# A change to a kernel

A Trainium2 kernel in Tile for eight cores. Each change is traced through the code before it is run; then its result is given, and at the end why.

## The inputs

From the reference program:

~~~python
D_MODEL = 1024
BATCH = 1
SEQ = 512
DEPTH = 2
A_HEADS = 4
A_KDIM = 128
A_VDIM = 128
A_CHUNK = 64
B_GROUPS = 4
B_GDIM = 128
B_CHUNK = 128
C_QHEADS = 8
C_KVHEADS = 2
C_HDIM = 64
C_WINDOW = 128
C_BLOCK = 128
ROPE_THETA = 500000.0
ROPE_DIM = C_HDIM // 4
N_BRANCH = 3
D_FF = 4 * D_MODEL
EPS = 1e-6
A_KW = A_HEADS * A_KDIM
A_VW = A_HEADS * A_VDIM
B_W = B_GROUPS * B_GDIM
C_QW = C_QHEADS * C_HDIM
C_KVW = C_KVHEADS * C_HDIM
BRANCH_W = A_VW
SPLIT_SIZES = (A_KW, A_VW, A_KW, A_KW, A_VW, B_W, B_W, C_QW, C_KVW, C_KVW, N_BRANCH * D_MODEL)
D_IN = sum(SPLIT_SIZES)
kernel_name = 'hybrid_hgrn2_gmlp_swa_encoder'
_drawn_inputs = setup_float32
def setup_float32(seed: int = 0) -> dict:
    key = jax.random.key(0)
    ks = jax.random.split(key, 14)
    f32 = jnp.float32
    def nrm(k, shape, scale):
        return jax.random.normal(k, shape, f32) * scale
    return {
        'x': nrm(ks[0], (BATCH, SEQ, D_MODEL), 1.0),
        'w_in': nrm(ks[1], (DEPTH, D_MODEL, D_IN), D_MODEL ** -0.5),
        'ln1': 1.0 + nrm(ks[2], (DEPTH, D_MODEL), 0.02),
        'lb_logits': nrm(ks[3], (DEPTH, 2, A_KW), 0.5),
        'a_norm': 1.0 + nrm(ks[4], (DEPTH, A_VDIM), 0.02),
        'w_s': nrm(ks[5], (DEPTH, B_GROUPS, B_CHUNK, B_CHUNK), B_CHUNK ** -0.5),
        'b_s': 1.0 + nrm(ks[6], (DEPTH, B_GROUPS, B_CHUNK), 0.1),
        'sink': nrm(ks[7], (DEPTH, C_QHEADS), 0.5),
        'w_br': nrm(ks[8], (DEPTH, N_BRANCH, BRANCH_W, D_MODEL), BRANCH_W ** -0.5),
        'w_out': nrm(ks[9], (DEPTH, D_MODEL, D_MODEL), D_MODEL ** -0.5),
        'ln2': 1.0 + nrm(ks[10], (DEPTH, D_MODEL), 0.02),
        'w_up': nrm(ks[11], (DEPTH, D_MODEL, D_FF), D_MODEL ** -0.5),
        'w_down': nrm(ks[12], (DEPTH, D_FF, D_MODEL), D_FF ** -0.5),
        'final_norm': 1.0 + nrm(ks[13], (D_MODEL,), 0.02),
    }
def setup_float32(seed=0):
    import zlib
    import numpy as np
    out = dict(_drawn_inputs(seed))
    spreads = {}
    factors = {}
    for name, (base, spread) in spreads.items():
        noise = np.random.default_rng([zlib.crc32(name.encode()), seed]).standard_normal(out[name].shape)
        drawn = base * np.exp(spread * noise) if base else spread * noise
        out[name] = jnp.asarray(drawn.astype(out[name].dtype))
    for name, factor in factors.items():
        out[name] = (out[name] * factor).astype(out[name].dtype)
    return out
def setup_inputs():
    return {k: jnp.asarray(v).astype(jnp.bfloat16) for k, v in setup_float32(0).items()}
~~~

## The kernel

This version passes the check below. Parts that the changes do not touch are left out, as marked.

~~~python
import ml_dtypes
import numpy as np
from concourse import bass, mybir
A = mybir.AluOpType
F = mybir.ActivationFunctionType
X = mybir.AxisListType.X
BF = mybir.dt.bfloat16
F32 = mybir.dt.float32
U16 = mybir.dt.uint16
I32 = mybir.dt.int32
GROUPS = [list(range(8))]
EPS = 1e-6
# ... lines 13 to 25 left out
    ident = np.eye(128)
    perm = np.zeros((128, 128))
# ... lines 28 to 31 left out
    ones = np.ones((128, 128))
# ... lines 33 to 61 left out
def kernel(tc, ins, outs):
    nc = tc.nc
    V, S, T, G = nc.vector, nc.scalar, nc.tensor, nc.gpsimd
# ... lines 65 to 69 left out
    par = (pid % 2) * 64
# ... lines 71 to 75 left out
    ):
        def psum(name, main=False):
            return pp.tile([128, 512], F32, name=name, tag="main" if main else "side", bufs=5 if main else 3)
        def psum_bf(name, main=False):
            return pp.tile([128, 1024], BF, name=name, tag="main" if main else "side", bufs=5 if main else 3)
        def mm(out, lhsT, rhs, first, last, **kw):
            return T.matmul(out, lhsT=lhsT, rhs=rhs, start=first, stop=last, skip_group_check=True, **kw)
# ... lines 83 to 85 left out
        def after(inst, *earlier):
            for one in earlier:
                if one is not None:
                    tc.add_manual_dep(inst.ins, one.ins.name, SYNC, reason="pace")
# ... lines 90 to 95 left out
            def add(self, out, in_):
                self.todo.append((out, in_))
            def pump(self, n=None, anchor=None):
                n = len(self.todo) if n is None else n
                for _ in range(min(n, len(self.todo))):
                    prev = self.done[-self.depth] if len(self.done) >= self.depth else None
                    self.done.append(ld(*self.todo.pop(0), prev, anchor))
# ... lines 103 to 108 left out
        ident, ones, perm = cst[:, 0:128], cst[:, 128:256], cst[:, 256:384]
        m_prev, m_next = cst[:, 384:512], cst[:, 512:640]
        MX, MY, MU, MW = [[cst[:, 640 + 256 * n + 128 * d : 768 + 256 * n + 128 * d] for d in range(2)] for n in range(4)]
# ... lines 112 to 122 left out
        W = []
# ... lines 124 to 139 left out
        def in_parts(l):
            w, src = W[l], w_in[l]
            h, kv, p64 = (pid // 2) * 128, (pid // 4) * 64, pid * 64
            def part(dst, off, n):
                return dst, src[:, :, bass.ds(off, n)]
            return dict(
                f=[part(w["f"][:, :, 0:64], 1024 + p64, 64), part(w["f"][:, :, 64:128], 1536 + p64, 64)],
                c=[part(w["c"][:, :, 0:64], 3584 + p64, 64), part(w["c"][:, :, 64:128], 4096 + kv, 64)],
                tm=[
                    part(w["tm"][:, :, 0:128], 512 + h, 128),
                    part(w["tm"][:, :, 128:192], 4224 + kv, 64),
# ... lines 151 to 162 stand in the diff
        def o_parts(l):
            src = ins["w_out"][l].rearrange("(k p) n -> p k n", p=128)
            return [(W[l]["o"][:, k, :], src[:, k, :]) for k in range(8)]
        def up_parts(l):
            src = ins["w_up"][l].rearrange("(k p) n -> p k n", p=128)
            return [(W[l]["up"][:, k : k + 2, :], src[:, k : k + 2, :]) for k in range(0, 8, 2)]
        def dn_parts(l):
# ... lines 170 to 176 stand in the diff
        V.memset(eps[:, 0:1], EPS)
        V.memset(eps[:, 1:2], 40.0)
        forty = eps[:, 1:2]
        def rstd_exp(out, ss, scale, p=128):
            S.activation(out=out, in_=ss, func=F.Ln, scale=scale, bias=eps[0:p, 0:1])
            S.activation(out=out, in_=out, func=F.Exp, scale=-0.5)
        xT = sp.tile([128, 8, 64], F32, name="xT0", tag="xT", bufs=2)
# ... lines 184 to 190 left out
        S.copy(out=vec[:], in_=t[:, 0:NR])
        lnw = vec[:, 0:40].rearrange("p (w k) -> p w k", k=8)
        class Spread:
            def __init__(self, name, which, pieces):
                self.which, self.n, self.c = which, 8 // pieces, 0
                self.xn = sp.tile([128, 8, 512], BF, name="xn_" + name, tag="xn")
                self.rsb = sp.tile([128, 512], F32, name="rsb_" + name, tag="rsb")
# ... lines 198 to 204 stand in the diff
                c, sl = self.c, slice(self.n * self.c, self.n * self.c + self.n)
                self.last = V.tensor_tensor(out=self.xw[:, sl], in0=x_[:, sl], in1=bc(lnw[:, self.which, sl], 64), op=A.mult)
                dst = self.xn[:, sl]
# ... lines 208 to 228 stand in the diff
        ld(cst[:, 256:NC], c_packed[:, 256:NC])
        m_diag = cp.tile([128, 512], U16, name="m_diag")
        ld(m_diag[:], c_diag[:, :])
        rp = cp.tile([128, 1024], F32, name="rp")
        for one in parts["gz"]:
# ... lines 234 to 240 left out
        for one in parts["g"] + br_parts(0) + o_parts(0) + up_parts(0) + dn_parts(0):
            early.add(*one)
        early.pump()
        loads = early
# ... lines 245 to 248 left out
        zz = zeros("zz", [128, 128])
        vpad = zeros("vpad", [128, 4, 128])
        ybp = zeros("ybp", [128, 4, 128])
        st = zeros("st", [128, 8, 128])
        qo, ko = zeros("qo", [128, 512]), zeros("ko", [128, 512])
# ... lines 254 to 260 stand in the diff
        lb, noml = sm[:, 4:5], sm[:, 6:7]
        V.tensor_tensor(out=lb, in0=vec[:, 40:41], in1=vec[:, 41:42], op=A.subtract)
        V.tensor_scalar(out=lb, in0=lb, scalar1=80.0, scalar2=None, op0=A.min)
        S.activation(out=lb, in_=lb, func=F.Exp)
        V.tensor_scalar(out=lb, in0=lb, scalar1=1.0, scalar2=None, op0=A.add)
        V.reciprocal(out=lb, in_=lb)
        V.tensor_scalar(out=noml, in0=lb, scalar1=1.0, scalar2=None, op0=A.subtract)
        dlb = cp.tile([128, 128], F32, name="dlb")
        V.tensor_scalar(out=dlb[:], in0=ident, scalar1=lb, scalar2=None, op0=A.mult)
# ... lines 270 to 272 left out
        S.copy(out=lbB[:], in_=p[:, 0:128])
        wsT = []
        for l in range(2):
            wt = cp.tile([128, 128], BF, name=f"wsT{l}")
            t = psum_bf("wst")
            T.transpose(t[:, 0:128], W[l]["ws"][:], ident)
            S.copy(out=wt[:], in_=t[:, 0:128])
            wsT.append(wt)
        def sigmoid(out, z, tmp):
            V.tensor_scalar(out=tmp, in0=z, scalar1=-40.0, scalar2=None, op0=A.max)
# ... lines 283 to 351 stand in the diff
                    for d in range(2):
# ... lines 353 to 399 stand in the diff
            pd = [psum("pdf", True), psum("pdb", True)]
            for b in range(8):
                i, j = b // 2, b % 2
# ... lines 403 to 429 stand in the diff
                o_ = poA[j][:, 64 * i : 64 * i + 64]
                tk = slice(64 * j, 64 * j + 64)
# ... lines 432 to 449 stand in the diff
                    mm(p[:, 0:128], ident, m_prev, False, n == 3)
# ... lines 451 to 581 stand in the diff
            po = psum("pout")
            with tc.collective(replica_groups=GROUPS, shared_outs=[xa[:]], sems=4) as cc:
                for c in range(4):
                    sl = slice(2 * c, 2 * c + 2)
                    for j in range(2 * c, 2 * c + 2):
                        for k in range(8):
                            mm(po[:, 64 * j : 64 * j + 64], w["o"][:, k, 128 * j : 128 * j + 128], mT[:, k, :], k == 0, k == 7)
                    V.tensor_tensor(out=x2[:, sl], in0=po[:, 128 * c : 128 * c + 128].rearrange("p (j f) -> p j f", j=2), in1=xT[:, sl], op=A.add)
                    V.tensor_tensor(out=xh[:, sl], in0=x2[:, sl], in1=bc(lnw[:, 2 + l, sl], 64), op=A.mult)
                    n = cc.remote_dma_broadcast_einops(
# ... lines 592 to 625 stand in the diff
                for c in range(4):
                    dsend = sp.tile([128, 8, 2, 64], BF, name=f"ds{c}", tag="gtmp", bufs=2)
                    for jj in range(2):
                        j = 2 * c + jj
                        p = psum("pdn")
# ... lines 631 to 633 left out
                    n = cc.remote_dma_broadcast_einops(rda[:, c], dsend[:].rearrange("p s j f -> p s (j f)"), remote_sem=cc.sems[c], rearrange="R p S f -> S p R f")
                    cc.wait_inc(cc.sems[c], n, acquire=[rda[:, c]])
            psr = psum("psr", True)
            def finish(c):
                for r in range(8):
                    mm(psr[:, 128 * c : 128 * c + 128], ident, rda[:, c, r, :], r == 0, r == 7)
# ... lines 640 to 655 stand in the diff
        sq = sp.tile([128, 8, 64], BF, name="sq_fin", tag="sq")
        for c in range(4):
            finish(c)
            sl = slice(2 * c, 2 * c + 2)
# ... lines 660 to 668 left out
        with tc.collective(replica_groups=GROUPS, shared_outs=[fa[:]], sems=4) as cc:
            for c in range(4):
                piece = t[0:64, 256 * c : 256 * c + 256]
# ... lines 672 to 675 left out
                n = cc.remote_dma_broadcast_einops(fa[:, c], fo[:, c, :], remote_sem=cc.sems[c], repeat="R p f -> S p R f")
                cc.wait_inc(cc.sems[c], n, acquire=[fa[:, c]])
        for c in range(4):
            ld(outs[0][0][:, 256 * c : 256 * c + 256].rearrange("(r p) f -> p r f", r=8), fa[:, c])
~~~

## The check

Each version is built for the chip and then run in the instruction-level simulator with its race detector on. The run must end, and the outputs must be finite and agree with the reference within bounds. A version can fail by a data race, a semaphore race, a deadlock, NaN or inf, wrong values, a read of memory that it has not written, or a refusal by the build. The simulator fills memory that was never written with NaN and refuses most reads of bytes that still belong to an earlier tile. Tile gives a tile its slot at its first write; tiles of one tag take their slots in the order in which the code first writes them, while other ready work may be reordered; a deadlock over slots is found when the kernel is built.

## Change 1, to the kernel above

~~~diff
--- before.py
+++ after.py
@@ -151,12 +151,10 @@
                     part(w["tm"][:, :, 192:256], 3072 + p64, 64),
                     part(w["tm"][:, :, 256:320], 2560 + p64, 64),
                 ],
-                q=[part(w["q"][:, :, 0:64], p64, 64)],
+                q=[part(w["q"][:, :, 64 * d : 64 * d + 64], p64, 64) for d in range(2)],
                 gz=[(w["gz"][:, k : k + 2, :], src[:, k : k + 2, bass.ds(4352 + pid * 384, 384)]) for k in range(0, 8, 2)],
                 g=[(w["g"][:, k : k + 2, :], src[:, k : k + 2, 2048:2560]) for k in range(0, 8, 2)],
             )
-        def dup_q(l):
-            G.tensor_copy(W[l]["q"][:, :, 64:128], W[l]["q"][:, :, 0:64])
         def br_parts(l):
             src = ins["w_br"][l].rearrange("b (k p) n -> p (b k) n", p=128)
             return [(W[l]["br"][:, k, :], src[:, k, :]) for b in (2, 1, 0) for k in range(4 * b, 4 * b + 4)]
@@ -170,7 +168,7 @@
             src = ins["w_down"][l].rearrange("(k p) n -> p k n", p=128)
             return [(W[l]["dn"][:, k, :], src[:, k, :]) for k in range(4)]
         parts = in_parts(0)
-        for one in parts["f"] + parts["c"]:
+        for one in parts["f"] + parts["q"]:
             ld(*one)
         S.preload_act_table_set(LNEXP)
         eps = cp.tile([128, 2], F32, name="eps")
@@ -198,7 +196,6 @@
                 self.xw = sp.tile([128, 8, 64], BF, name="xw_" + name, tag="xw")
                 self.sq = sp.tile([128, 8, 64], BF, name="sq_" + name, tag="sq")
                 self.rs = sp.tile([128, 64], F32, name="rs_" + name, tag="rs")
-                self.ss = None
                 self.block = tc.collective(replica_groups=GROUPS, shared_outs=[self.xn[:], self.rsb[:]], sems=pieces + 1)
                 self.last = None
             def piece(self, cc, x_):
@@ -208,21 +205,21 @@
                 n = cc.remote_dma_broadcast_einops(dst.rearrange("p k (r f) -> p k r f", r=8), self.xw[:, sl], remote_sem=cc.sems[c], repeat="R p k f -> S p k R f")
                 cc.wait_inc(cc.sems[c], n, acquire=[dst])
                 S.activation(out=self.sq[:, sl], in_=x_[:, sl], func=F.Square)
-                if self.ss is None:
-                    self.ss = psum("ss_spread")
-                for k in range(sl.start, sl.stop):
-                    mm(self.ss[:, 0:64], ones, self.sq[:, k, :], k == 0, k == 7)
                 self.c += 1
-                if sl.stop == 8:
-                    rstd_exp(self.rs[:], self.ss[:, 0:64], 1.0 / 1024)
-                    n = cc.remote_dma_broadcast_einops(self.rsb[:].rearrange("p (r f) -> p r f", r=8), self.rs[:], remote_sem=cc.sems[self.c], repeat="R p f -> S p R f")
-                    cc.wait_inc(cc.sems[self.c], n, acquire=[self.rsb[:]])
+            def scale(self, cc):
+                ss = psum("ss_spread")
+                for k in range(8):
+                    mm(ss[:, 0:64], ones, self.sq[:, k, :], k == 0, k == 7)
+                rstd_exp(self.rs[:], ss[:, 0:64], 1.0 / 1024)
+                n = cc.remote_dma_broadcast_einops(self.rsb[:].rearrange("p (r f) -> p r f", r=8), self.rs[:], remote_sem=cc.sems[self.c], repeat="R p f -> S p R f")
+                cc.wait_inc(cc.sems[self.c], n, acquire=[self.rsb[:]])
         sent = Spread("l0", 0, 2)
         with sent.block as cc:
             sent.piece(cc, xT)
             sent.piece(cc, xT)
+            sent.scale(cc)
         early = Chain(3)
-        for key in ("tm", "q"):
+        for key in ("tm", "c"):
             for one in parts[key]:
                 early.add(*one)
         early.pump(anchor=sent.last)
@@ -254,7 +251,6 @@
         atd = [zeros("atf", [128, 256]), zeros("atb", [128, 256])]
         onef = cp.tile([128, 128], F32, name="onef")
         G.memset(onef[:], 1.0)
-        dup_q(0)
         sm = cp.tile([128, 16], F32, name="sm")
         V.tensor_copy(sm[:, 0:2], sinks[:])
         V.tensor_scalar(out=sm[:, 2:4], in0=sm[:, 0:2], scalar1=-1.0, scalar2=None, op0=A.mult)
@@ -283,69 +279,90 @@
             S.activation(out=tmp, in_=tmp, func=F.Exp, scale=-1.0)
             S.activation(out=tmp, in_=tmp, func=F.Ln, bias=1.0)
             S.activation(out=out, in_=tmp, func=F.Exp, scale=-1.0)
-        for l in range(2):
+        E_ = mybir.EngineType
+        engines = {E_.PE, E_.Activation, E_.DVE, E_.Pool}
+        def layer(l, sent, xT):
             w = W[l]
             bs, sink, nsink, anorm = vec[:, 42 + l : 43 + l], sm[:, l : l + 1], sm[:, 2 + l : 3 + l], vec[:, 44 + l : 45 + l]
             xn, rsb, rs = sent.xn, sent.rsb, sent.rs
-            def proj(wt, name, main=False):
-                p = psum(name, main)
-                for k in range(8):
-                    mm(p[:], wt[:, k, :], xn[:, k, :], k == 0, k == 7)
-                return p
             def f32t(name, tag=None):
                 return sp.tile([128, 512], F32, name=name, tag=tag or name)
             def bft(name):
                 return sp.tile([128, 512], BF, name=name)
             def quarters(ap):
                 return ap.rearrange("p (i c) -> p i c", i=4)
-            pz, pc = psum("pz", True), psum("pc")
+            def cols(wt, p, k0=0, k1=8):
+                for k in range(k0, k1):
+                    mm(p[:], wt[:, k, :], xn[:, k, :], k == 0, k == 7)
+            yA = sp.tile([128, 8, 64], BF, name="yA")
+            yB = sp.tile([128, 8, 64], BF, name="yB")
+            yC = sp.tile([128, 8, 64], BF, name="yC")
+            tg = sp.tile([128, 8, 3, 64], BF, name="tg")
+            stat = sp.tile([128, 8], F32, name="stat")
+            stats = sp.tile([128, 8, 8], F32, name="stats")
+            rC = sp.tile([128, 8, 64], BF, name="rC")
+            rG = sp.tile([128, 8, 192], BF, name="rG")
+            rB = sp.tile([128, 8, 64], BF, name="rB")
+            rA = sp.tile([128, 8, 64], BF, name="rA")
+            pz, pq = psum("pz", True), psum("pq", True)
             mm(pz[:], zz[0:1, :], vpad[0:1].rearrange("p i c -> p (i c)"), True, False)
             for c in range(4):
                 for i in range(4):
                     for k in (2 * c, 2 * c + 1):
                         mm(pz[:, 128 * i : 128 * i + 128], xn[:, k, 128 * i : 128 * i + 128], w["f"][:, k, :], False, k == 7)
-                for k in (2 * c, 2 * c + 1):
-                    mm(pc[:], w["c"][:, k, :], xn[:, k, :], k == 0, k == 7)
+                cols(w["q"], pq, 2 * c, 2 * c + 2)
+            qb = bft("qb")
+            S.activation(out=qb[:], in_=pq[:], func=F.Copy, scale=noml if l else -1.0)
+            block = tc.collective(replica_groups=GROUPS, shared_outs=[stats[:], rC[:], rG[:], rB[:], rA[:]], sems=5)
+            cc = block.__enter__()
+            def a2a(dst, src, k):
+                n = cc.remote_dma_broadcast_einops(dst[:], src, remote_sem=cc.sems[k], rearrange="R p S f -> S p R f")
+                cc.wait_inc(cc.sems[k], n, acquire=[dst[:]])
+            tms = sp.tile([128, 4, 320], BF, name="tms")
+            ptm = {}
+            def token_major(i):
+                ptm[i] = psum("ptm")
+                for k in range(8):
+                    mm(ptm[i][:, 0:320], xn[:, k, 128 * i : 128 * i + 128], w["tm"][:, k, :], k == 0, k == 7)
+            def token_out(i):
+                S.activation(out=tms[:, i, :], in_=ptm[i][:, 0:320], func=F.Copy, scale=rsT[:, i : i + 1])
+            vA = tms[:, :, 0:128]
+            token_major(0)
             prs = psum("prs")
             for i in range(4):
                 mm(prs[:, i : i + 1], rsb[0:1, 128 * i : 128 * i + 128], onef[0:1, 0:1], True, True)
             rsT = sp.tile([128, 4], F32, name="rsT")
             V.tensor_copy(rsT[:], prs[:, 0:4])
+            token_major(1)
+            token_major(2)
+            cosr, sinr = f32t("cosr"), f32t("sinr")
+            G.tensor_tensor(out=cosr[:], in0=rp[:, 0:512], in1=rsb[:], op=A.mult)
+            G.tensor_tensor(out=sinr[:], in0=rp[:, 512:1024], in1=rsb[:], op=A.mult)
             e, L1 = f32t("e"), f32t("L1")
             L1b = sp.tile([128, 4, 128], BF, name="L1b")
             for i in range(4):
                 sl = slice(128 * i, 128 * i + 128)
                 V.tensor_scalar(out=e[:, sl], in0=pz[:, sl], scalar1=rsT[:, i : i + 1], scalar2=-40.0, op0=A.mult, op1=A.max)
+            token_out(0)
             for h in range(2):
                 sl = slice(256 * h, 256 * h + 256)
                 S.activation(out=e[:, sl], in_=e[:, sl], func=F.Exp, scale=-1.0)
-                S.activation(out=L1[:, sl], in_=e[:, sl], func=F.Ln, bias=1.0)
                 l1b = L1b[:, 2 * h : 2 * h + 2, :]
                 l1 = L1[:, sl].rearrange("p (i c) -> p i c", i=2)
                 if l == 0:
+                    S.activation(out=L1[:, sl], in_=e[:, sl], func=F.Ln, bias=1.0)
                     V.tensor_copy(l1b, l1)
                 else:
                     le = sp.tile([128, 2, 128], F32, name="le", bufs=2)
                     V.tensor_tensor(out=le[:], in0=e[:, sl].rearrange("p (i c) -> p i c", i=2), in1=lbB[:].unsqueeze(1).broadcast_to([128, 2, 128]), op=A.mult)
+                    S.activation(out=L1[:, sl], in_=e[:, sl], func=F.Ln, bias=1.0)
                     S.activation(out=le[:], in_=le[:], func=F.Ln, bias=1.0)
                     V.tensor_tensor(out=l1b, in0=l1, in1=le[:], op=A.subtract)
             rr = f32t("rr")
             S.activation(out=rr[:], in_=L1[:], func=F.Exp, scale=-1.0)
+            token_out(1)
             kkT = bft("kkT")
             V.tensor_scalar(out=kkT[:], in0=rr[:], scalar1=1.0, scalar2=None, op0=A.subtract)
-            tms = sp.tile([128, 4, 320], BF, name="tms")
-            for i in range(4):
-                p = psum("ptm")
-                for k in range(8):
-                    mm(p[:, 0:320], xn[:, k, 128 * i : 128 * i + 128], w["tm"][:, k, :], k == 0, k == 7)
-                if i % 2:
-                    V.tensor_scalar(out=tms[:, i, :], in0=p[:, 0:320], scalar1=rsT[:, i : i + 1], scalar2=None, op0=A.mult)
-                else:
-                    S.activation(out=tms[:, i, :], in_=p[:, 0:320], func=F.Copy, scale=rsT[:, i : i + 1])
-            vA = tms[:, :, 0:128]
-            pY = psum("pY", True)
-            for d in range(2):
-                mm(quarters(pY[:])[:, :, 64 * d : 64 * d + 64], MY[d], L1b[:, :, 64 * d : 64 * d + 64], True, True)
             def sums(M, name):
                 p = psum(name, True)
                 for i in range(4):
@@ -353,47 +370,43 @@
                         mm(p[64 * d : 64 * d + 64, 128 * i : 128 * i + 128], L1b[:, i, 64 * d : 64 * d + 64], M[d], True, True)
                 return p
             pX = sums(MX, "pX")
-            pD = psum("pD", True)
+            pY = psum("pY", True)
+            for d in range(2):
+                mm(quarters(pY[:])[:, :, 64 * d : 64 * d + 64], MY[d], L1b[:, :, 64 * d : 64 * d + 64], True, True)
+            pD = psum("pD")
             for i in range(4):
                 mm(pD[:, 2 * i : 2 * i + 2], L1b[:, i, :], MT, True, True)
+            xx = f32t("xx")
+            V.tensor_scalar(out=xx[:], in0=pX[:], scalar1=80.0, scalar2=-80.0, op0=A.min, op1=A.max)
             E2T = bft("E2T")
             S.activation(out=E2T[:], in_=pY[:], func=F.Exp, scale=-1.0)
             dec = sp.tile([128, 8], F32, name="dec")
             S.activation(out=dec[:], in_=pD[:, 0:8], func=F.Exp, scale=-1.0)
+            token_out(2)
+            token_major(3)
+            pW = sums(MW, "pW")
+            pU = sums(MU, "pU")
             ksT = bft("ksT")
             V.tensor_tensor(out=ksT[:], in0=kkT[:], in1=E2T[:], op=A.mult)
-            xx = f32t("xx")
-            V.tensor_scalar(out=xx[:], in0=pX[:], scalar1=80.0, scalar2=-80.0, op0=A.min, op1=A.max)
             pk = psum_bf("pk", True)
             for i in range(4):
                 T.transpose(pk[:, 128 * i : 128 * i + 128], kkT[:, 128 * i : 128 * i + 128], ident)
+            Ek, Ed, Wx, E1 = bft("Ek"), bft("Ed"), bft("Wx"), bft("E1")
+            S.activation(out=Ek[:], in_=xx[:], func=F.Exp)
+            S.activation(out=Ed[:], in_=xx[:], func=F.Exp, scale=-1.0)
+            token_out(3)
+            S.activation(out=Wx[:], in_=pW[:], func=F.Exp, scale=-1.0)
+            S.activation(out=E1[:], in_=pU[:], func=F.Exp, scale=-1.0)
             pS = [psum("pS0", True), psum("pS1", True)]
             for i in range(4):
                 for j in range(2):
                     mm(pS[j][:, 128 * i : 128 * i + 128], ksT[64 * j : 64 * j + 64, 128 * i : 128 * i + 128], vA[64 * j : 64 * j + 64, i, :], True, True)
-            Ek, Ed = bft("Ek"), bft("Ed")
-            S.activation(out=Ek[:], in_=xx[:], func=F.Exp)
-            S.activation(out=Ed[:], in_=xx[:], func=F.Exp, scale=-1.0)
-            pq = proj(w["q"], "pq")
-            qb = bft("qb")
-            V.scalar_tensor_tensor(out=qb[:], in0=pq[:], scalar=noml if l else -1.0, in1=rsb[:], op0=A.mult, op1=A.mult)
-            zc = bft("zc")
-            V.tensor_tensor(out=zc[:], in0=pc[:], in1=rsb[:], op=A.mult)
-            psw = psum("psw")
-            mm(psw[:], perm, zc[:], True, True)
-            t1 = bft("t1")
-            G.tensor_tensor(out=t1[:], in0=zc[:], in1=rp[:, 0:512], op=A.mult)
-            t2 = bft("t2")
-            V.tensor_tensor(out=t2[:], in0=psw[:], in1=rp[:, 512:1024], op=A.mult)
-            S.copy(out=vpad[:, :, bass.ds(par, 64)], in_=tms[:, :, 128:192])
-            def blk(b, lo, hi):
-                return pS[b % 2][lo:hi, 128 * (b // 2) : 128 * (b // 2) + 128]
-            V.tensor_copy(st[0:64, 1, :], blk(0, 0, 64))
-            V.tensor_copy(st[64:128, 6, :], blk(7, 64, 128))
-            for n in range(1, 7):
-                V.scalar_tensor_tensor(out=st[0:64, n + 1, :], in0=st[0:64, n, :], scalar=dec[0:64, n : n + 1], in1=blk(n, 0, 64), op0=A.mult, op1=A.add)
-                m = 7 - n
-                V.scalar_tensor_tensor(out=st[64:128, m - 1, :], in0=st[64:128, m, :], scalar=dec[64:128, m : m + 1], in1=blk(m, 64, 128), op0=A.mult, op1=A.add)
+            av, au = tms[:, :, 192:256], tms[:, :, 256:320]
+            gt = sp.tile([128, 2, 4, 64], F32, name="gt")
+            gub = sp.tile([128, 2, 4, 64], F32, name="gub")
+            gv, gu = gub[:, 0], gub[:, 1]
+            G.tensor_tensor(out=gt[:, 0], in0=av, in1=av, op=A.mult)
+            G.tensor_tensor(out=gt[:, 1], in0=au, in1=au, op=A.mult)
             kd, qd, qi = bft("kd"), bft("qd"), bft("qi")
             V.tensor_tensor(out=kd[:], in0=pk[:, 0:512], in1=Ek[:], op=A.mult)
             V.tensor_tensor(out=qd[:], in0=qb[:], in1=Ed[:], op=A.mult)
@@ -403,27 +416,56 @@
                 for d in range(2):
                     ft = slice(64 * d, 64 * d + 64)
                     mm(pd[d][64 * j : 64 * j + 64, 64 * i : 64 * i + 64], kd[ft, 64 * b : 64 * b + 64], qd[ft, 64 * b : 64 * b + 64], True, True)
-            for d in range(2):
-                V.copy_predicated(atd[d][:], m_diag[:, 256 * d : 256 * d + 256], pd[d][:, 0:256])
-            pW = sums(MW, "pW")
-            Wx = bft("Wx")
-            S.activation(out=Wx[:], in_=pW[:], func=F.Exp, scale=-1.0)
             def half(ap, d, h):
                 return ap[64 * d : 64 * d + 64, 0:512].rearrange("p (b h t) -> p b h t", h=2, t=32)[:, :, h, :]
             for d in range(2):
                 V.tensor_tensor(out=half(ko, d, d), in0=half(pk, d, d), in1=half(Wx, d, d), op=A.mult)
                 V.tensor_tensor(out=half(qo, d, 1 - d), in0=half(qb, d, 1 - d), in1=half(Wx, d, 1 - d), op=A.mult)
+            pc = psum("pc")
+            cols(w["c"], pc)
             pO = psum("pO", True)
             for b in range(8):
                 i, j = b // 2, b % 2
                 mm(pO[64 * j : 64 * j + 64, 64 * i : 64 * i + 64], ko[:, 64 * b : 64 * b + 64], qo[:, 64 * b : 64 * b + 64], True, True)
+            S.copy(out=vpad[:, :, bass.ds(par, 64)], in_=tms[:, :, 128:192])
+            zc = bft("zc")
+            S.copy(out=zc[:], in_=pc[:])
             ato = sp.tile([128, 256], BF, name="ato")
             S.copy(out=ato[:], in_=pO[:, 0:256])
-            pU = sums(MU, "pU")
-            E1 = bft("E1")
-            S.activation(out=E1[:], in_=pU[:], func=F.Exp, scale=-1.0)
-            V.tensor_tensor(out=qi[:], in0=qb[:], in1=E1[:], op=A.mult)
-            yA = sp.tile([128, 8, 64], BF, name="yA")
+            def blk(b, lo, hi):
+                return pS[b % 2][lo:hi, 128 * (b // 2) : 128 * (b // 2) + 128]
+            V.tensor_copy(st[0:64, 1, :], blk(0, 0, 64))
+            V.tensor_copy(st[64:128, 6, :], blk(7, 64, 128))
+            for n in range(1, 7):
+                V.scalar_tensor_tensor(out=st[0:64, n + 1, :], in0=st[0:64, n, :], scalar=dec[0:64, n : n + 1], in1=blk(n, 0, 64), op0=A.mult, op1=A.add)
+                m = 7 - n
+                V.scalar_tensor_tensor(out=st[64:128, m - 1, :], in0=st[64:128, m, :], scalar=dec[64:128, m : m + 1], in1=blk(m, 64, 128), op0=A.mult, op1=A.add)
+                if n == 2:
+                    for d in range(2):
+                        V.copy_predicated(atd[d][:], m_diag[:, 256 * d : 256 * d + 256], pd[d][:, 0:256])
+                if n == 4:
+                    V.tensor_tensor(out=qi[:], in0=qb[:], in1=E1[:], op=A.mult)
+            pgz = {}
+            def gate_mm(b):
+                pgz[b] = psum("pgz")
+                cols(w["gz"][:, :, 128 * b : 128 * b + 128], pgz[b])
+            gate_mm(0)
+            psw = psum("psw")
+            mm(psw[:], perm, zc[:], True, True)
+            t1, t2 = bft("t1"), bft("t2")
+            G.tensor_tensor(out=t1[:], in0=zc[:], in1=cosr[:], op=A.mult)
+            C1 = 0.044715 * 1.5957691216057308
+            for c, a in ((0, av), (1, au)):
+                V.scalar_tensor_tensor(out=gt[:, c], in0=gt[:, c], scalar=1.0 / 0.044715, in1=a, op0=A.add, op1=A.mult)
+            S.activation(out=gt[:], in_=gt[:], func=F.Exp, scale=-C1)
+            V.tensor_tensor(out=t2[:], in0=psw[:], in1=sinr[:], op=A.mult)
+            V.tensor_scalar(out=gt[:], in0=gt[:], scalar1=1e18, scalar2=None, op0=A.min)
+            S.activation(out=gt[:], in_=gt[:], func=F.Ln, bias=1.0)
+            S.activation(out=gt[:], in_=gt[:], func=F.Exp, scale=-1.0)
+            qh = sp.tile([64, 512], BF, name="qh")
+            kh = sp.tile([64, 512], BF, name="kh")
+            V.tensor_tensor(out=qh[:], in0=t1[0:64, :], in1=t2[0:64, :], op=A.add)
+            V.tensor_tensor(out=kh[:], in0=t1[64:128, :], in1=t2[64:128, :], op=A.add)
             poA = [psum("poA0", True), psum("poA1", True)]
             for b in range(8):
                 i, j = b // 2, b % 2
@@ -432,18 +474,29 @@
                 for n, at in enumerate((atd[0], atd[1], ato)):
                     mm(o_, vA[tk, i, :], at[tk, 64 * i : 64 * i + 64], n == 0, False)
                 mm(o_, st[:, b, :], qi[:, 64 * b : 64 * b + 64], False, True)
-            yAv = yA[:].rearrange("p (i j) f -> p i j f", j=2)
-            S.copy(out=yAv[:, :, 0, :], in_=quarters(poA[0][:, 0:256]))
-            V.tensor_copy(yAv[:, :, 1, :], quarters(poA[1][:, 0:256]))
-            qh = sp.tile([64, 512], BF, name="qh")
-            kh = sp.tile([64, 512], BF, name="kh")
-            V.tensor_tensor(out=qh[:], in0=t1[0:64, :], in1=t2[0:64, :], op=A.add)
-            V.tensor_tensor(out=kh[:], in0=t1[64:128, :], in1=t2[64:128, :], op=A.add)
-            mx = sp.tile([128, 16], F32, name="mx")
+            for j in range(2):
+                V.tensor_tensor(
+                    out=yA[:].rearrange("p (i j) f -> p i j f", j=2)[:, :, j, :],
+                    in0=quarters(poA[j][:, 0:256]),
+                    in1=rsb[:].rearrange("p (i j f) -> p i j f", j=2, f=64)[:, :, j, :],
+                    op=A.mult,
+                )
+            a2a(rA, yA[:], 4)
+            V.tensor_tensor(out=gv, in0=gt[:, 0], in1=av, op=A.mult)
+            sqv = sp.tile([128, 4, 64], F32, name="sqv")
+            S.activation(out=sqv[:], in_=gv, func=F.Square)
+            V.tensor_reduce(out=stat[:, 0:4], in_=gv, axis=X, op=A.add)
+            V.tensor_reduce(out=stat[:, 4:8], in_=sqv[:], axis=X, op=A.add)
+            n = cc.remote_dma_broadcast_einops(stats[:], stat[:], remote_sem=cc.sems[0], repeat="R p f -> S p R f")
+            cc.wait_inc(cc.sems[0], n, acquire=[stats[:]])
+            G.tensor_tensor(out=gu, in0=gt[:, 1], in1=au, op=A.mult)
+            mx = sp.tile([128, 24], F32, name="mx")
+            V.tensor_scalar(out=mx[:, 16:20], in0=rsT[:], scalar1=0.125, scalar2=None, op0=A.mult)
+            V.tensor_scalar(out=mx[:, 20:24], in0=rsT[:], scalar1=-0.125, scalar2=None, op0=A.mult)
             pr = sp.tile([128, 4, 384], BF, name="pr", tag="pr")
             spans = [(max(0, n - 1), min(3, n + 1) + 1) for n in range(4)]
             for n, (lo, hi) in enumerate(spans):
-                p = psum("psc")
+                p = psum("psc", True)
                 nk = (hi - lo) * 128
                 mm(p[:, 0:nk], qh[:, 128 * n : 128 * n + 128], kh[:, 128 * lo : 128 * hi], True, False)
                 if n > 0:
@@ -451,131 +504,111 @@
                 if n < 3:
                     mm(p[:, nk - 128 : nk], ident, m_next, False, True)
                 V.reduce_max(out=mx[:, n : n + 1], in_=p[:, 0:nk], axis=X)
-                V.tensor_scalar(out=mx[:, 4 + n : 5 + n], in0=mx[:, n : n + 1], scalar1=-0.125, scalar2=nsink, op0=A.mult, op1=A.min)
-                S.activation(out=pr[:, n, 0:nk], in_=p[:, 0:nk], func=F.Exp, scale=0.125, bias=mx[:, 4 + n : 5 + n], accum_out=mx[:, 8 + n : 9 + n])
+                V.tensor_scalar(out=mx[:, 4 + n : 5 + n], in0=mx[:, n : n + 1], scalar1=mx[:, 20 + n : 21 + n], scalar2=nsink, op0=A.mult, op1=A.min)
+                S.activation(out=pr[:, n, 0:nk], in_=p[:, 0:nk], func=F.Exp, scale=mx[:, 16 + n : 17 + n], bias=mx[:, 4 + n : 5 + n], accum_out=mx[:, 8 + n : 9 + n])
             S.activation(out=mx[:, 12:16], in_=mx[:, 4:8], func=F.Exp, bias=sink)
+            def sigmoid_in(b):
+                g_ = sp.tile([128, 512], F32, name="gtmp", bufs=2)
+                V.tensor_tensor(out=g_[:], in0=pgz[b][:], in1=rsb[:], op=A.mult)
+                V.tensor_scalar(out=g_[:], in0=g_[:], scalar1=-40.0, scalar2=None, op0=A.max)
+                return g_
+            def sigmoid_out(out, g_):
+                S.activation(out=g_, in_=g_, func=F.Exp, scale=-1.0)
+                S.activation(out=g_, in_=g_, func=F.Ln, bias=1.0)
+                S.activation(out=out, in_=g_, func=F.Exp, scale=-1.0)
+            v8 = lambda ap: ap.rearrange("p (s f) -> p s f", s=8)
+            gate_mm(1)
             V.tensor_tensor(out=mx[:, 8:12], in0=mx[:, 8:12], in1=mx[:, 12:16], op=A.add)
             V.reciprocal(out=mx[:, 8:12], in_=mx[:, 8:12])
+            for n in range(4):
+                nk = (spans[n][1] - spans[n][0]) * 128
+                V.tensor_scalar(out=pr[:, n, 0:nk], in0=pr[:, n, 0:nk], scalar1=mx[:, 8 + n : 9 + n], scalar2=None, op0=A.mult)
+            g0 = sigmoid_in(0)
             pT = sp.tile([128, 4, 384], BF, name="pT")
             for n, (lo, hi) in enumerate(spans):
                 nk = (hi - lo) * 128
-                V.tensor_scalar(out=pr[:, n, 0:nk], in0=pr[:, n, 0:nk], scalar1=mx[:, 8 + n : 9 + n], scalar2=None, op0=A.mult)
-                t = psum_bf("ptr")
+                t = psum_bf("ptr", True)
                 for b in range(hi - lo):
                     T.transpose(t[:, 128 * b : 128 * b + 128], pr[:, n, 128 * b : 128 * b + 128], ident)
                 S.copy(out=pT[:, n, 0:nk], in_=t[:, 0:nk])
-            poC = psum("poC")
+            gate_mm(2)
+            poC = psum("poC", True)
             for n, (lo, hi) in enumerate(spans):
                 for b in range(lo, hi):
                     mm(poC[:, 128 * n : 128 * n + 128], vpad[:, b, :], pT[:, n, 128 * (b - lo) : 128 * (b - lo) + 128], b == lo, b == hi - 1)
-            yC = sp.tile([128, 8, 64], BF, name="yC")
-            S.copy(out=yC[:], in_=poC[:].rearrange("p (s f) -> p s f", s=8))
-            gub = sp.tile([128, 2, 4, 64], F32, name="gub")
-            gt = sp.tile([128, 2, 4, 64], F32, name="gt")
-            stat = sp.tile([128, 8], F32, name="stat")
-            sqv = sp.tile([128, 4, 64], F32, name="sqv")
-            for c in range(2):
-                a = tms[:, :, 192 + 64 * c : 256 + 64 * c]
-                g_, o_ = gt[:, c], gub[:, c]
-                V.tensor_tensor(out=g_, in0=a, in1=a, op=A.mult)
-                V.tensor_scalar(out=g_, in0=g_, scalar1=0.044715 * 1.5957691216057308, scalar2=1.5957691216057308, op0=A.mult, op1=A.add)
-                V.tensor_tensor(out=g_, in0=g_, in1=a, op=A.mult)
-                S.activation(out=g_, in_=g_, func=F.Exp, scale=-1.0)
-                V.tensor_scalar(out=g_, in0=g_, scalar1=1e18, scalar2=None, op0=A.min)
-                S.activation(out=g_, in_=g_, func=F.Ln, bias=1.0)
-                S.activation(out=g_, in_=g_, func=F.Exp, scale=-1.0)
-                V.tensor_tensor(out=o_, in0=g_, in1=a, op=A.mult)
-                if c == 0:
-                    V.tensor_reduce(out=stat[:, 0:4], in_=o_, axis=X, op=A.add)
-                    V.tensor_tensor(out=sqv[:], in0=o_, in1=o_, op=A.mult)
-                    V.tensor_reduce(out=stat[:, 4:8], in_=sqv[:], axis=X, op=A.add)
-            gv, gu = gub[:, 0], gub[:, 1]
-            stats = sp.tile([128, 8, 8], F32, name="stats")
-            rC = sp.tile([128, 8, 64], BF, name="rC")
-            rG = sp.tile([128, 8, 192], BF, name="rG")
-            rB = sp.tile([128, 8, 64], BF, name="rB")
-            rA = sp.tile([128, 8, 64], BF, name="rA")
-            tg = sp.tile([128, 8, 3, 64], BF, name="tg")
-            with tc.collective(replica_groups=GROUPS, shared_outs=[stats[:], rC[:], rG[:], rB[:], rA[:]], sems=5) as cc:
-                def a2a(dst, src, k):
-                    n = cc.remote_dma_broadcast_einops(dst[:], src, remote_sem=cc.sems[k], rearrange="R p S f -> S p R f")
-                    cc.wait_inc(cc.sems[k], n, acquire=[dst[:]])
-                n = cc.remote_dma_broadcast_einops(stats[:], stat[:], remote_sem=cc.sems[0], repeat="R p f -> S p R f")
-                cc.wait_inc(cc.sems[0], n, acquire=[stats[:]])
-                ms = sp.tile([128, 16], F32, name="ms")
-                V.tensor_reduce(out=ms[:, 0:8], in_=stats[:].rearrange("p r c -> p c r"), axis=X, op=A.add)
-                V.tensor_scalar(out=ms[:, 0:8], in0=ms[:, 0:8], scalar1=1.0 / 512, scalar2=None, op0=A.mult)
-                mean, var, sq_, y = ms[:, 0:4], ms[:, 4:8], ms[:, 8:12], ms[:, 12:16]
-                V.tensor_tensor(out=sq_, in0=mean, in1=mean, op=A.mult)
-                V.tensor_tensor(out=var, in0=var, in1=sq_, op=A.subtract)
-                V.tensor_scalar(out=var, in0=var, scalar1=0.0, scalar2=None, op0=A.max)
-                rstd_exp(y, var, 1.0)
-                vn = sp.tile([128, 4, 64], BF, name="vn")
-                for i in range(4):
-                    V.tensor_scalar(out=vn[:, i, :], in0=gv[:, i, :], scalar1=mean[:, i : i + 1], scalar2=y[:, i : i + 1], op0=A.subtract, op1=A.mult)
-                pm = psum("pm")
-                mm(pm[:, 0:256], wsT[l][:], vn[:], True, True)
-                V.scalar_tensor_tensor(out=ybp[:, :, bass.ds(par, 64)], in0=pm[:, 0:256].rearrange("p (i c) -> p i c", i=4), scalar=bs, in1=gu, op0=A.add, op1=A.mult)
-                t = psum_bf("ybt")
-                for i in range(4):
-                    T.transpose(t[:, 128 * i : 128 * i + 128], ybp[:, i, :], ident)
-                yB = sp.tile([128, 8, 64], BF, name="yB")
-                V.tensor_copy(yB[:], t[:, 0:512].rearrange("p (s f) -> p s f", s=8))
-                for b in range(3):
-                    p = psum("pgz")
-                    for k in range(8):
-                        mm(p[:], w["gz"][:, k, 128 * b : 128 * b + 128], xn[:, k, :], k == 0, k == 7)
-                    gtmp = sp.tile([128, 512], F32, name="gtmp", bufs=2)
-                    V.tensor_tensor(out=gtmp[:], in0=p[:], in1=rsb[:], op=A.mult)
-                    v8 = lambda ap: ap.rearrange("p (s f) -> p s f", s=8)
-                    sigmoid(tg[:, :, b, :], v8(gtmp[:]), v8(gtmp[:]))
-                pg = psum("pg")
-                for h in range(4):
-                    for k in range(8):
-                        mm(pg[:, 64 * h : 64 * h + 64], w["g"][:, k, 128 * h : 128 * h + 128], sent.xw[:, k, :], k == 0, k == 7)
-                zg = sp.tile([128, 256], F32, name="zg")
-                V.tensor_tensor(out=quarters(zg[:]), in0=quarters(pg[:, 0:256]), in1=rs[:].unsqueeze(1).broadcast_to([128, 4, 64]), op=A.mult)
-                sg = sp.tile([128, 256], F32, name="sg")
-                sigmoid(sg[:], zg[:], sg[:])
-                V.scalar_tensor_tensor(out=sg[:], in0=zg[:], scalar=anorm, in1=sg[:], op0=A.mult, op1=A.mult)
-                a2a(rA, yA[:], 4)
-                a2a(rC, yC[:], 1)
-                a2a(rB, yB[:], 3)
-                a2a(rG, tg[:].rearrange("p s b f -> p s (b f)"), 2)
+            V.tensor_copy(yC[:], v8(poC[:]))
+            a2a(rC, yC[:], 1)
+            ms = sp.tile([128, 16], F32, name="ms")
+            V.tensor_reduce(out=ms[:, 0:8], in_=stats[:].rearrange("p r c -> p c r"), axis=X, op=A.add)
+            V.tensor_scalar(out=ms[:, 0:8], in0=ms[:, 0:8], scalar1=1.0 / 512, scalar2=None, op0=A.mult)
+            mean, var, sq_, y = ms[:, 0:4], ms[:, 4:8], ms[:, 8:12], ms[:, 12:16]
+            V.tensor_tensor(out=sq_, in0=mean, in1=mean, op=A.mult)
+            V.tensor_tensor(out=var, in0=var, in1=sq_, op=A.subtract)
+            V.tensor_scalar(out=var, in0=var, scalar1=0.0, scalar2=None, op0=A.max)
+            rstd_exp(y, var, 1.0)
+            sigmoid_out(tg[:, :, 0, :], v8(g0[:]))
+            g1 = sigmoid_in(1)
+            vn = sp.tile([128, 4, 64], BF, name="vn")
+            for i in range(4):
+                V.tensor_scalar(out=vn[:, i, :], in0=gv[:, i, :], scalar1=mean[:, i : i + 1], scalar2=y[:, i : i + 1], op0=A.subtract, op1=A.mult)
+            pm = psum("pm", True)
+            mm(pm[:, 0:256], wsT[l][:], vn[:], True, True)
+            V.scalar_tensor_tensor(out=ybp[:, :, bass.ds(par, 64)], in0=pm[:, 0:256].rearrange("p (i c) -> p i c", i=4), scalar=bs, in1=gu, op0=A.add, op1=A.mult)
+            t = psum_bf("ybt", True)
+            for i in range(4):
+                T.transpose(t[:, 128 * i : 128 * i + 128], ybp[:, i, :], ident)
+            V.tensor_copy(yB[:], v8(t[:, 0:512]))
+            a2a(rB, yB[:], 3)
+            pg = psum("pg", True)
+            for h in range(4):
+                for k in range(8):
+                    mm(pg[:, 64 * h : 64 * h + 64], w["g"][:, k, 128 * h : 128 * h + 128], sent.xw[:, k, :], k == 0, k == 7)
+            zg = sp.tile([128, 256], F32, name="zg")
+            sg = sp.tile([128, 256], F32, name="sg")
+            V.tensor_tensor(out=quarters(zg[:]), in0=quarters(pg[:, 0:256]), in1=rs[:].unsqueeze(1).broadcast_to([128, 4, 64]), op=A.mult)
+            V.tensor_scalar(out=sg[:], in0=zg[:], scalar1=-40.0, scalar2=None, op0=A.max)
+            oa = sp.tile([128, 4, 64], F32, name="oa")
+            va = rA[:].rearrange("p (h two) f -> p h two f", two=2)
+            V.tensor_tensor(out=oa[:], in0=va[:, :, 0, :], in1=va[:, :, 1, :], op=A.add)
+            sqa = sp.tile([128, 4, 64], BF, name="sqa")
+            S.activation(out=sqa[:], in_=oa[:], func=F.Square)
+            psa = psum("psa", True)
+            mm(psa[:, 0:256], ones, sqa[:], True, True)
+            sigmoid_out(sg[:], sg[:])
+            rsa = sp.tile([128, 256], F32, name="rsa")
+            rstd_exp(rsa[:], psa[:, 0:256], 1.0 / 128)
+            V.scalar_tensor_tensor(out=sg[:], in0=zg[:], scalar=anorm, in1=sg[:], op0=A.mult, op1=A.mult)
+            oaf = oa[:].rearrange("p h f -> p (h f)")
+            V.tensor_tensor(out=oaf, in0=oaf, in1=sg[:], op=A.mult)
+            ya = sp.tile([128, 4, 64], BF, name="ya")
+            V.tensor_tensor(out=ya[:].rearrange("p h f -> p (h f)"), in0=oaf, in1=rsa[:], op=A.mult)
+            sigmoid_out(tg[:, :, 1, :], v8(g1[:]))
+            g2 = sigmoid_in(2)
+            sigmoid_out(tg[:, :, 2, :], v8(g2[:]))
+            a2a(rG, tg[:].rearrange("p s b f -> p s (b f)"), 2)
+            block.__exit__(None, None, None)
             def pair_sum(src, name):
                 o = sp.tile([128, 4, 64], BF, name=name)
                 v = src[:].rearrange("p (h two) f -> p h two f", two=2)
                 V.tensor_tensor(out=o[:], in0=v[:, :, 0, :], in1=v[:, :, 1, :], op=A.add)
                 return o
             yc = pair_sum(rC, "yc")
-            oa = sp.tile([128, 4, 64], F32, name="oa")
-            va = rA[:].rearrange("p (h two) f -> p h two f", two=2)
-            V.tensor_tensor(out=oa[:], in0=va[:, :, 0, :], in1=va[:, :, 1, :], op=A.add)
-            sqa = sp.tile([128, 4, 64], BF, name="sqa")
-            S.activation(out=sqa[:], in_=oa[:], func=F.Square)
-            psa = psum("psa")
-            mm(psa[:, 0:256], ones, sqa[:], True, True)
-            rsa = sp.tile([128, 256], F32, name="rsa")
-            rstd_exp(rsa[:], psa[:, 0:256], 1.0 / 128)
-            oaf = oa[:].rearrange("p h f -> p (h f)")
-            V.tensor_tensor(out=oaf, in0=oaf, in1=sg[:], op=A.mult)
-            ya = sp.tile([128, 4, 64], BF, name="ya")
-            V.tensor_tensor(out=ya[:].rearrange("p h f -> p (h f)"), in0=oaf, in1=rsa[:], op=A.mult)
             yb = pair_sum(rB, "yb")
             rg = rG[:].rearrange("p r (b f) -> p (r b) f", b=3)
             mg = {}
-            for b, yv in ((2, yc), (1, yb), (0, ya)):
-                p = psum(f"pbr{b}")
+            pbr = {}
+            for b, yv in ((0, ya), (2, yc), (1, yb)):
+                p = pbr[b] = psum(f"pbr{b}", True)
                 for j in range(8):
                     for k in range(4):
                         mm(p[:, 64 * j : 64 * j + 64], w["br"][:, 4 * b + k, 128 * j : 128 * j + 128], yv[:, k, :], k == 0, k == 3)
+            for b in (0, 2, 1):
                 m = sp.tile([128, 8, 64], BF, name=f"mg{b}")
-                V.tensor_tensor(out=m[:], in0=rg[:, 8 * b : 8 * b + 8, :], in1=p[:].rearrange("p (j f) -> p j f", j=8), op=A.mult)
+                V.tensor_tensor(out=m[:], in0=rg[:, 8 * b : 8 * b + 8, :], in1=pbr[b][:].rearrange("p (j f) -> p j f", j=8), op=A.mult)
                 mg[b] = m
-            m12 = sp.tile([128, 8, 64], BF, name="m12")
-            V.tensor_tensor(out=m12[:], in0=mg[2][:], in1=mg[1][:], op=A.add)
             mT = sp.tile([128, 8, 64], BF, name="mT")
-            V.tensor_tensor(out=mT[:], in0=m12[:], in1=mg[0][:], op=A.add)
+            V.tensor_tensor(out=mT[:], in0=mg[0][:], in1=mg[2][:], op=A.add)
+            V.tensor_tensor(out=mT[:], in0=mT[:], in1=mg[1][:], op=A.add)
             x2 = sp.tile([128, 8, 64], F32, name="x2", tag="L1")
             xh = sp.tile([128, 8, 64], BF, name="xh")
             xa = sp.tile([128, 8, 512], BF, name="xa")
@@ -592,34 +625,31 @@
                         xa[:, sl].rearrange("p k (r f) -> p k r f", r=8), xh[:, sl], remote_sem=cc.sems[c], repeat="R p k f -> S p k R f"
                     )
                     cc.wait_inc(cc.sems[c], n, acquire=[xa[:, sl]])
+            pu = [psum(f"pu{n}", True) for n in range(4)]
             sq2 = sp.tile([128, 8, 64], BF, name="sq2", tag="sq")
             S.activation(out=sq2[:], in_=x2[:], func=F.Square)
-            pss = psum("pss")
-            for k in range(8):
-                mm(pss[:, 0:64], ones, sq2[:, k, :], k == 0, k == 7)
-            ss2 = pss[:, 0:64]
             r2 = sp.tile([128, 64], F32, name="r2")
-            V.tensor_scalar(out=r2[:], in0=ss2, scalar1=1.0 / 1024, scalar2=EPS, op0=A.mult, op1=A.add)
-            V.reciprocal(out=r2[:], in_=r2[:])
-            pu = [psum(f"pu{n}", True) for n in range(4)]
             for c in range(4):
                 for n in range(4):
                     for k in (2 * c, 2 * c + 1):
                         mm(pu[n][:], w["up"][:, k, 128 * n : 128 * n + 128], xa[:, k, :], k == 0, k == 7)
+                if c == 2:
+                    pss = psum("pss")
+                    for k in range(8):
+                        mm(pss[:, 0:64], ones, sq2[:, k, :], k == 0, k == 7)
+                    V.tensor_scalar(out=r2[:], in0=pss[:, 0:64], scalar1=1.0 / 1024, scalar2=EPS, op0=A.mult, op1=A.add)
+                    V.reciprocal(out=r2[:], in_=r2[:])
             hh = sp.tile([128, 4, 512], BF, name="hh", tag="pr")
-            made = None
             for n in range(4):
                 rl = sp.tile([128, 512], BF, name="rl", tag="le", bufs=2)
-                r_ = S.activation(out=rl[:], in_=pu[n][:], func=F.Relu)
-                made = made or r_
+                made = S.activation(out=rl[:], in_=pu[n][:], func=F.Relu)
                 V.tensor_tensor(out=hh[:, n, :], in0=rl[:], in1=rl[:], op=A.mult)
             if l == 0:
                 parts = in_parts(1)
-                for key in ("f", "c", "tm", "q", "gz", "g"):
+                for key in ("f", "q", "tm", "c", "gz", "g"):
                     for one in parts[key]:
                         loads.add(*one)
                 loads.pump(anchor=made)
-                dup_q(1)
             x3 = sp.tile([128, 8, 64], F32, name="x3", tag="xT", bufs=2)
             rda = sp.tile([128, 4, 8, 128], BF, name="rda")
             with tc.collective(replica_groups=GROUPS, shared_outs=[rda[:]], sems=4) as cc:
@@ -640,16 +670,20 @@
                 sl = slice(2 * c, 2 * c + 2)
                 V.tensor_tensor(out=x3[:, sl], in0=psr[:, 128 * c : 128 * c + 128].rearrange("p (j f) -> p j f", j=2), in1=r2[:].unsqueeze(1).broadcast_to([128, 2, 64]), op=A.mult)
                 V.tensor_tensor(out=x3[:, sl], in0=x3[:, sl], in1=x2[:, sl], op=A.add)
-            if l == 0:
-                sent = Spread("l1", 1, 4)
-                with sent.block as cc:
-                    for c in range(4):
-                        finish(c)
-                        sent.piece(cc, x3)
-                xT = x3
-                for one_ in br_parts(1) + o_parts(1) + up_parts(1) + dn_parts(1):
-                    loads.add(*one_)
-                loads.pump(anchor=sent.last)
+            return x2, x3, finish
+        with tc.manual_schedule(engines=engines):
+            x2, x3, finish = layer(0, sent, xT)
+            sent = Spread("l1", 1, 4)
+            with sent.block as cc:
+                for c in range(4):
+                    finish(c)
+                    sent.piece(cc, x3)
+                sent.scale(cc)
+            xT = x3
+            for one_ in br_parts(1) + o_parts(1) + up_parts(1) + dn_parts(1):
+                loads.add(*one_)
+            loads.pump(anchor=sent.last)
+            x2, x3, finish = layer(1, sent, xT)
         t = psum_bf("fint")
         pss = psum("fss")
         xw = sp.tile([128, 8, 64], BF, name="xw_fin", tag="xw")
~~~

### Trace

1. The hunks, in order.
 - `in_parts`: `q` becomes two DMA loads into `w["q"]` columns 0:64 and 64:128. `dup_q` and both calls go.
 - Load order: f and q first, then tm and c.
 - `Spread`: the sum of squares moves from `piece` to `scale(cc)`, with one side PSUM tile and semaphore index `self.c`.
 - The loop becomes `layer(l, sent, xT)` under `tc.manual_schedule` for PE, Activation, DVE and Pool.
 - `qb` loses its `rsb` factor and `yA` gains it.
 - `zc` loses its factor, new `cosr` and `sinr` carry it, and `mx` grows to 24 columns with `rsT` in the softmax scale.
 - The gate projections and the GELU are re-ordered, and the five-semaphore collective opens early.
 - Several PSUM tiles move to tag main (5 slots). `pbr` is held three at a time.
 - The up projection's `pss` moves inside its loop, and the `made` anchor becomes the last Relu.

2. The q load. Before, columns 64:128 were copied from 0:64. Now d=0 and d=1 both read source offset `p64`, width 64. The bytes are the same and every column is written before `cols(w["q"], pq, ...)`. Closed.

3. `Spread.scale`. For l0, pieces=2, so `self.c` is 2 after both pieces and `sems=3` has index 2. For l1, c is 4 of 5. The squares for k=0..7 are all written by the pieces. Each semaphore has one send and one wait. Closed by `sems=pieces + 1`.

4. Python scope. `parts` is local to `layer`, assigned under `l == 0` just before its use. `loads` is only read. `rsT` is a closure variable of `token_out`, assigned before `token_out(0)`. `finish` closes over that layer's `psr`, `rda`, `x2`, `x3` and `r2`, and is returned. Closed.

5. Side slots (3), with engine order fixed.
 - `ptm0`, `prs` and `ptm1` fill them. `ptm2` needs a release, and `V.tensor_copy(rsT[:], prs[:, 0:4])` stands before it.
 - `pD` needs `ptm0`, read by `token_out(0)`, earlier. `ptm3` comes after `token_out(1)` and `token_out(2)`.
 - `pc`, `pgz0` and `psw` make three, and `ptm3` was read by `token_out(3)`.
 - `pgz1` comes after the readers of `pc` and `psw`. `pgz2` comes after `sigmoid_in(0)`.
 - `pout` and `pss` have earlier releases. No slot cycle.

6. Main slots (5).
 - `pz`, `pq`, `pX`, `pY`, `pW` fill them. `pU` takes the slot of `pq` or `pz`, whose readers stand earlier.
 - `pk`, `pS0` and `pS1` need releases from `pX` and `pY`, given by `xx` and `E2T`. `pd` needs `pW` and `pU`, read by `Wx` and `E1` before it.
 - The five are then `pk`, `pS0`, `pS1`, `pd0`, `pd1`. `pO` waits for `pk`, whose last reader is the `ko` product, placed before `pO`.
 - `poA0` and `poA1` follow `ato`, the state chain and `copy_predicated`.
 - Each `psc`, `ptr`, `poC`, `pm`, `ybt`, `pg` and `psa` has its reader ahead of the fifth later tile. Three `pbr`, then four `pu`, then `psr` also fit.
 - Does any first write wait on an instruction later in its own engine's order? None found.

7. SBUF tags. `x2` shares `L1`, last read in `finish`, before layer 1 writes `L1`. `hh` shares `pr`, whose transposes are earlier. `sq`, `xw`, `xn`, `rsb` and `rs` are re-written after their layer 0 readers. `cosr` and `sinr` add 4 KiB per partition. The weight tile lines are left out, so no total can be formed.

8. The long collective. Semaphore 0 carries stats, 1 `rC`, 2 `rG`, 3 `rB`, 4 `rA`: one send and one wait each. `rA` is read inside the block after its `wait_inc` with `acquire`, as `stats` is. Every core runs the same order, so no core waits on a peer's later send. How `manual_schedule` treats these is not printed.

9. Engine rules. The operands of Pool's products (`rp`, `rsb`, `cosr`, `sinr`, `tms`, `gt`, `gub`, `zc`, `t1`) are all SBUF, which matters because GPSIMD cannot reach PSUM (the Trainium skill, "PSUM — Partial Sum Buffer"). `S.activation(..., func=F.Copy, scale=noml)` takes a [128,1] fp32 pointer like `token_out`. The two pointer scalars `mx[:, 20 + n ...]` and `nsink` are both fp32. `pz` and `pq` interleave, but in different banks, so neither start flag clears the other's bits. `pss` amid `pu` likewise.

10. Branch A arithmetic. `qd`, `qi` and `qo` are linear in `qb`, so the factor can move to the result. `poA[j]` column 64·i+f is token 64(2i+j)+f, and `rsb` viewed as `(i j f)` picks the same token. For i=0, j=1 that is token 64; for i=3, j=1 the last is 511. Correct.

11. Branch B arithmetic. `(a² + 1/0.044715)·a` under `scale=-C1` gives -1.5957(a + 0.044715a³), the former argument. Statistics and clamp are the same.

12. Branch C arithmetic. Before, `zc = pc·rsb`, so q and k each carried one rstd and the scale was 0.125. Now `zc = pc`, `t1 = zc·cosr` with `cosr = rp·rsb` on all 128 partitions, and `t2 = psw·sinr` likewise. Does `qh` still lack its factor, so that the softmax must supply it? `qh` is `t1[0:64] + t2[0:64]`, and both terms hold `rsb[t]`. `kh` holds it too. The product therefore already equals the old score.

13. Yet `scale=mx[:, 16 + n : 17 + n]` is `0.125·rsT`, and the max uses `-0.125·rsT`. The query token's rstd is applied twice. `rsb` is filled on all partitions by `repeat="R p f -> S p R f"` from a `ones` matmul, so partitions 0:64 are not exempt. No later line divides it out. Max and exponent agree with each other, so nothing overflows; the softmax is only flatter or sharper.

14. Size of the error. Layer 0 input is standard normal over 1024 features, so rstd is within a few percent of 1 and the effect is slight. After layer 0 the residual has gained the merged branches (about 0.3 variance) and a squared-ReLU MLP (about 1.5), so rstd is near 0.6 in layer 1. Scores of spread about 1 shrink to 0.6. Over about 257 keys the branch C error is near 0.045 rms, against an output near 0.1. Through gates, `w_out` and the last MLP it leaves roughly 1 to 2 percent rms in the final output. The bounds of the check are not printed, so this could lie on either side.

15. Remaining places. `mT` sums the same three products in another order with an in-place add. `r2` is computed at c=2 and used only in `finish`. The merged gate layout is unchanged. These close.

16. Weighing. No race, slot cycle, unwritten read or illegal operand was found. The one certain fault is the doubled rstd of the queries, on every schedule and finite. Whether it exceeds the bounds depends on layer 1. The forecast is wrong values, with real doubt because branch C contributes little.

Verdict before the run: it gives wrong values (chance of passing: 42 in 100).

### Result

The version passed the check.

## Why change 1 passed

A near version was refused by the build:

~~~text
AssertionError: scalar_tensor_tensor: in0 and in1 cannot both be in PSUM; an instruction reads at most one non-scalar input from PSUM (copy one to SBUF first)
~~~

From that version to this one:

~~~diff
--- before.py
+++ after.py
@@ -642,10 +642,7 @@
             hh = sp.tile([128, 4, 512], BF, name="hh", tag="pr")
             for n in range(4):
-                if n % 2:
-                    V.scalar_tensor_tensor(out=hh[:, n, :], in0=pu[n][:], scalar=0.0, in1=pu[n][:], op0=A.max, op1=A.mult)
-                else:
-                    rl = sp.tile([128, 512], BF, name="rl", tag="le", bufs=2)
-                    made = S.activation(out=rl[:], in_=pu[n][:], func=F.Relu)
-                    V.tensor_tensor(out=hh[:, n, :], in0=rl[:], in1=rl[:], op=A.mult)
+                rl = sp.tile([128, 512], BF, name="rl", tag="le", bufs=2)
+                made = S.activation(out=rl[:], in_=pu[n][:], func=F.Relu)
+                V.tensor_tensor(out=hh[:, n, :], in0=rl[:], in1=rl[:], op=A.mult)
             if l == 0:
                 parts = in_parts(1)
~~~

The version most easily breaks on values. `zc` now holds raw `pc`, `cosr` and `sinr` supply `rsb` to both `qh` and `kh`, and `scale=mx[:, 16 + n : 17 + n]` supplies the query's rstd again. The printed code holds this extra factor. The run shows only that the outputs stayed within the bounds; how far they moved was not run. Likely reasons: rstd is near 1 in layer 0, and branch C averages about 257 keys and is small beside the normalised branch A. The bound and the exponent, from `mx[:, 20 + n : 21 + n]` and `mx[:, 16 + n : 17 + n]`, share the factor, so the exponential stays bounded.

The near version broke on an operand rule. It gave `in0=pu[n][:]` and `in1=pu[n][:]` to one `scalar_tensor_tensor`; the message states that an instruction reads at most one non-scalar input from PSUM. Here `made = S.activation(out=rl[:], in_=pu[n][:], func=F.Relu)` puts the value in SBUF, and the product reads `rl` twice. The new Vector products with PSUM, such as `poA[j]` with `rsb` and `psw` with `sinr`, also have one such input. The Trainium skill's page "PSUM — Partial Sum Buffer" says that on the chip the second PSUM input reads as zeros without an error.

The trace in hindsight. The forecast was wrong. Step 13 read the doubled factor correctly, and the passing version has it. Step 14 went wrong in use: it estimated "roughly 1 to 2 percent rms", wrote that this "could lie on either side", and step 16 still made it the forecast. Its numbers hold on a recount: the merged branches come to about 0.35 where it wrote 0.3, variance 1 + 0.35 + 1.5 still gives rstd near 0.6, and the branch C change is near 0.045. The same numbers gave no ground for ranking a failure above a pass, although the bounds are not printed. The change is scaled by a gate near one half, and reaches a residual whose rms already exceeds 1.5, in a bfloat16 kernel. The `BF` tiles and the normalisation by `rsa` in branch A were printed.

Step 9 checked Pool's operands and the pointer scalars but never the count of PSUM tensor inputs per Vector instruction. It did not visit `V.tensor_tensor(out=hh[:, n, :], in0=rl[:], in1=rl[:], op=A.mult)`, the place where the near version failed.

To carry over. When a normalising factor is moved through a branch, count it on each path, and where one is doubled, carry the error to the final output before ranking it as a failure. When products are moved to Vector, count the PSUM tensor inputs of each instruction.
